# A change to a kernel

A Trainium2 kernel in raw Bass. Each change is traced through the code before it is run; then its result is given, and at the end why.

## The inputs

From the reference program:

~~~python
D_MODEL = 1024
BATCH = 1
SEQ = 128
DEPTH = 2
DEC_BATCH = 1
DEC_SEQ = 1024
PAST_LEN = 128
GRID_W = 64
EPS = 1e-6
D_A = 512
SHORT_K = 3
EMB_DIM = 33
FILT_ORDER = 64
DECAY_TARGET = 1e-2
FAST_DECAY_PCT = 0.3
SLOW_DECAY_PCT = 1.5
MIN_DECAY = math.log(DECAY_TARGET) / SLOW_DECAY_PCT
MAX_DECAY = math.log(DECAY_TARGET) / FAST_DECAY_PCT
N_HEADS_B = 8
Q_RANK = 256
KV_RANK = 256
NOPE_DIM = 64
ROPE_DIM = 32
V_DIM = 64
ROPE_BASE = 10000.0
D_B = N_HEADS_B * V_DIM
QK_DIM = NOPE_DIM + ROPE_DIM
ATTN_SCALE = 1.0 / math.sqrt(QK_DIM)
Q_BLOCK = 128
D_C = 1024
N_GROUPS_C = 8
G_C = D_C // N_GROUPS_C
N_EVEN = (DEPTH + 1) // 2
N_ODD = DEPTH // 2
IN_E = 4 * D_A + Q_RANK + KV_RANK + ROPE_DIM + D_B
SPLIT_E = [3 * D_A, 4 * D_A, 4 * D_A + Q_RANK, 4 * D_A + Q_RANK + KV_RANK, 4 * D_A + Q_RANK + KV_RANK + ROPE_DIM]
kernel_name = 'hybrid_hyena_mla_fnet_prefix_step'
~~~

The reference program's inputs, by name, type and shape:

~~~text
x_prompt: float32 [1, 128, 1024]
x_sample: float32 [1, 1024, 1024]
c: float32 [1, 1024]
cache_ckv: float32 [1, 1, 128, 256]
cache_krope: float32 [1, 1, 128, 32]
c_ctx: float32 [1024]
norm_g: float32 [2, 1024]
w_mod: float32 [2, 1024, 3072]
b_mod: float32 [2, 3072]
w_in_e: float32 [1, 1024, 3104]
conv_w: float32 [1, 3, 1536]
conv_b: float32 [1, 1536]
filt_w1: float32 [1, 33, 64]
filt_b1: float32 [1, 64]
filt_w2: float32 [1, 64, 64]
filt_b2: float32 [1, 64]
filt_w3: float32 [1, 64, 1024]
hyena_skip: float32 [1, 512]
q_norm_g: float32 [1, 256]
kv_norm_g: float32 [1, 256]
w_uq: float32 [1, 256, 768]
w_ukv: float32 [1, 256, 1024]
w_out_e: float32 [1, 1024, 1024]
w_in_o: float32 [1, 1024, 2048]
fnet_w: float32 [1, 8, 128, 128]
w_out_o: float32 [1, 1024, 1024]
final_g: float32 [1024]
~~~

## The kernel

This version passes the check below. Parts that the changes do not touch are left out, as marked.

~~~python
import math
from contextlib import ExitStack
import numpy as np
import concourse.bass as bass
from concourse import mybir
F32 = mybir.dt.float32
F32R = mybir.dt.float32r
ALU = mybir.AluOpType
ACT = mybir.ActivationFunctionType
P = 128
D = 1024
KT = D // P
LS, LP = 1024, 128
TOK = LS + LP
NT = TOK // P
PROMPT = NT - 1
# ... lines 17 to 20 left out
CA = DA // P
# ... lines 22 to 24 left out
HEADS, NOPE, ROPE, VD, RANK = 8, 64, 32, 64, 256
# ... lines 26 to 34 left out
GROUPS = 8
FQ = HALF // 2 + 2
LAT = 2 * RANK + ROPE
R_BMOD, R_NG, R_CW, R_CB, R_SKIP, R_ALL = 0, 48, 64, 100, 112, 116
# ... lines 39 to 42 left out
def build(nc, T):
    ctx = ExitStack()
    with ctx:
# ... lines 46 to 55 left out
        def split(ap, a):
            return ap.rearrange("p (a b) -> p a b", a=a)
        H, H_r = sb("H", 18432, True)
        H2 = 9216
        SCR, SCR_r = sb("SCR", 9600, True)
        WR, WR_r = sb("WR", 5120, True)
        KV, KV_r = sb("KV", 12544, True)
        WX, WX_r = sb("WX", 1024, True)
        KR_, VR = KV[:, 0:7424], KV[:, 7424:12544]
        bank = ctx.enter_context(nc.psum_tensor("bank", [P, 8, 512], F32))
        def banks(b, n, lo, hi):
            return bank[:, b:b + n, :].rearrange("p a n -> p (a n)")[:, lo:hi]
        ident = sb("ident", P)
        ones = sb("ones", P)
# ... lines 70 to 73 left out
        modc = split(sb("modc", 96)[:, :], 48)
        gsc = split(sb("gsc", 32)[:, :], 16)
# ... lines 76 to 89 left out
        ssq = sb("ssq", 3 * NT)
        rstd = sb("rstd", 3 * NT)
# ... lines 92 to 95 left out
        nmax = sb("nmax", 2)
        rsum = sb("rsum", 2)
        rinv = sb("rinv", 2)
# ... lines 99 to 105 stand in the diff
        zz = H[:, H2:H2 + NK * 4 * DA].rearrange("p (k q n) -> p k q n", k=NK, q=4)
# ... lines 107 to 118 stand in the diff
        ga = SCR[:, 3 * TOK:4 * TOK]
        gb = SCR[:, 4 * TOK:5 * TOK]
        f_z = KR_[:, 4864:4864 + TOK]
        f_x = KR_[:, 6144:6144 + TOK]
        f_r = KR_[:, 0:TOK]
        f_h = [split(SCR[:, 1024 * i:1024 * (i + 1)], 2) for i in range(2)]
# ... lines 125 to 131 left out
        ti = [split(m, 4) for m in (WR[:, 0:2048], WR[:, 2048:4096], SCR[:, 0:2048], SCR[:, 2048:4096])]
        qT = [SCR[:, TOK * i:TOK * (i + 1)] for i in range(2)]
        px = [SCR[:, TOK * (2 + i):TOK * (3 + i)] for i in range(2)]
        pT = [split(SCR[:, TOK * (4 + i):TOK * (5 + i)], NT) for i in range(2)]
        sgate = SCR[:, TOK * 6:TOK * 7]
        vpair = split(SCR[:, TOK * 7:TOK * 7 + 10 * P], 10)
# ... lines 138 to 146 stand in the diff
        xg_in = [SCR[:, 4096 + TOK * (2 + i):4096 + TOK * (3 + i)] for i in range(2)]
        w_v = split(WR[:, 0:1024], 2)
        w_q = [split(WR[:, 1024 + 256 * i:1280 + 256 * i], 2) for i in range(2)]
        w_k = [split(WR[:, 1536 + 128 * i:1664 + 128 * i], 2) for i in range(2)]
        rtmp = WR[:, 1792:2176]
# ... lines 152 to 159 stand in the diff
        vall = split(VR[:, :], 10)
        uT = VR[:, 0:TOK]
        sg = VR[:, TOK:2 * TOK]
# ... lines 163 to 170 stand in the diff
        tl = KR_[:, 0:16 * FQ].rearrange("p (n q k) -> p n q k", n=NK, q=4)
        cd = split(KR_[:, 4128:4644], 2)
        tt = split(KR_[:, 4644:5676], 4)
        yt = KR_[:, 5676:6828]
        cg = KR_[:, 6828:7084]
        tlp = split(KR_[:, 7084:7340], 2)
# ... lines 177 to 181 left out
        x_in = sems("x_in", NT)
        x_sq, x_rs, x_n = sem("x_sq"), sem("x_rs"), sem("x_n")
        x_T, h_full, h_hi, h_lo = sem("x_T"), sem("h_full"), sem("h_hi"), sem("h_lo")
# ... lines 185 to 200 left out
        wv_in, wq_in, v_all_mm, v_all_cp = sem("wv_in"), sems("wq_in", 2), sem("v_all_mm"), sem("v_all_cp")
        dg_made, dg_mm, gb_cp = sem("dg_made"), sem("dg_mm"), sem("gb_cp")
        pj_mm, pj_q, pj_k = sem("pj_mm"), sem("pj_q"), sem("pj_k")
        v_pair, pads_made = sem("v_pair"), sem("pads_made")
# ... lines 205 to 207 left out
        wo_in, wo_his, wo_los = sems("wo_in", 2), sem("wo_his"), sem("wo_los")
        y_his, y_los = sem("y_his"), sem("y_los")
        uw_his, uw_los, gw_his, gw_los = sem("uw_his"), sem("uw_los"), sem("gw_his"), sem("gw_los")
        g_mm, g_add = sem("g_mm"), sem("g_add")
        tl_in = sem("tl_in")
        ow_in, fw_in = sems("ow_in", 2), sem("fw_in")
        csw_mm, csw_cp, u_mm, u_cp, gt_mm, gt_cp = (sem(n) for n in ("csw_mm", "csw_cp", "u_mm", "u_cp", "gt_mm", "gt_cp"))
        ab_mm, ab_e, ab_o = sem("ab_mm"), sem("ab_e"), sem("ab_o")
        y_mm, cd_cp, y_rel, y_done = sem("y_mm"), sem("cd_cp"), sem("y_rel"), sem("y_done")
# ... lines 217 to 238 left out
        def _(sp):
# ... lines 240 to 245 left out
            for t in range(NT):
                src = T["x_prompt"] if t == PROMPT else T["x_sample"][t * P:(t + 1) * P, :]
# ... lines 248 to 250 left out
            with sp.Fori(1, 3) as i:
                for s in range(4):
                    src = T["w_mod"][bass.ds(i * 4 + s, 1)].rearrange("a p k n -> p a k n")
# ... lines 254 to 270 left out
            def w_load(j, ahead, used, c):
                src = T["w_in"][j, ahead:CA][bass.ds(c, 1)].rearrange("a p k n -> p a k n")
# ... lines 273 to 280 left out
            for a, b in ((0, 6), (6, 7), (7, 8)):
                sp.dma_start(decay[a] if b == a + 1 else WR[:, 2048:5120], T["decay"][:, a:b, :].rearrange("p t n -> p (t n)")).then_inc(dec_in, 16)
            sp.wait_ge(d_mm, 5 * CA - 1)
            sp.dma_start(decay[PROMPT], T["decay"][:, PROMPT, :]).then_inc(dec_in, 16)
# ... lines 285 to 312 left out
            for h in range(2):
                sp.dma_start(wo_raw[0][:, :, 512 * h:512 * (h + 1)], T["w_oe"][:, :, 512 * h:512 * (h + 1)]).then_inc(wo_in[h], 16)
            with sp.Fori(1, HEADS // 2) as i:
                for s in range(2):
                    sp.wait_ge(pj_mm, i * 14 + (7 * s - 7))
                    sp.dma_start(w_q[s].unsqueeze(1), T["w_q"][bass.ds(i * 2 + s, 1)].rearrange("a p k n -> p a k n")).then_inc(wq_in[s], 16)
                    sp.dma_start(w_k[s].unsqueeze(1), T["w_k"][bass.ds(i * 2 + s, 1)].rearrange("a p k n -> p a k n")).then_inc(wq_in[s], 16)
# ... lines 320 to 338 stand in the diff
                    sp.dma_start(o_raw[j].unsqueeze(1), T["w_io"][j, bass.ds(i, 1)].rearrange("a p k n -> p a k n")).then_inc(ow_in[j], 16)
                    if j == 0:
                        sp.wait_ge(csw_mm, i)
                        sp.dma_start(fw.unsqueeze(1), T["fnet_w"][bass.ds(i, 1)].rearrange("a p n -> p a n")).then_inc(fw_in, 16)
            sp.wait_ge(gt_mm, GROUPS)
            for h in range(2):
                sp.dma_start(wo_raw[1][:, :, 512 * h:512 * (h + 1)], T["w_oo"][:, :, 512 * h:512 * (h + 1)]).then_inc(wo_in[h], 16)
            sp.wait_ge(y_done, GROUPS + 1)
            for t in range(NT):
                sp.dma_start(xo[:, t, :], T["sp_1"][t]).then_inc(x_in[t], 16)
            sp.dma_start(fgb, T["final_g"].partition_broadcast(P)).then_inc(fg_in, 16)
            for t in range(NT):
                sp.wait_ge(out_ready, t + 1)
                dst = T["y_prompt"] if t == PROMPT else T["y_sample"][t * P:(t + 1) * P, :]
                sp.dma_start(dst, xo[:, t, :]).then_inc(st_out, 16)
# ... lines 354 to 356 left out
        def _(pe):
# ... lines 358 to 366 left out
            nc.tensor.transpose(bank[:, 7, P:P + 16], cond_rows[0:16, :], ident[0:16, 0:16]).then_inc(vec_T, 1)
# ... lines 368 to 375 left out
            pe.sem_inc(mr_cp, 4)
            with pe.Fori(0, 3) as i:
                for s in range(4):
                    pe.wait_ge(wm_in[s], i * 16 + 16)
                    pe.wait_ge(mr_cp, i * 4 + (s + 1))
                    product(bank[0:2, s, :], [(cond[:, k, :], wm[s][:, k, :]) for k in range(KT)]).then_inc(wm_used, 1)
            pe.wait_ge(mr_cp, 16)
# ... lines 383 to 401 stand in the diff
            for j in range(2):
                last = nc.tensor.transpose(bank[:, 6, j * P:(j + 1) * P], ckc[:, j * P:(j + 1) * P], ident[:, :])
            last.then_inc(l_T, 1)
# ... lines 405 to 427 left out
            for s in (d_rel[3], d_rel[4], v_rel6, v_rel7):
                pe.sem_inc(s, 1)
# ... lines 430 to 516 left out
            inverse(1, (2, 3))
            for c in range(2, CA):
                pe.wait_ge(i_done, c - 1)
# ... lines 520 to 536 stand in the diff
            with pe.Fori(0, HEADS // 2) as i:
                for s in range(2):
                    def project(s, steps):
                        for n in steps:
# ... lines 541 to 548 left out
                            wt, src, m = (w_q[s], cqT, P) if n < 3 else (w_k[s], keysT, NOPE)
                            a = KS3 * (n % 3) if n < 6 else KEYS
                            w = KS3 if n < 6 else P
                            product(bank[0:m, (3, 4, 5, 1, 0, 2, 3)[n], 0:w], [(wt[:, k, 0:m], src[:, k, a:a + w]) for k in range(2)]).then_inc(pj_mm, 1)
# ... lines 553 to 606 left out
                    if s == 0:
                        project(1, range(3, 5))
                    outputs(NT - 1)
# ... lines 610 to 644 stand in the diff
                    last = nc.tensor.matmul(bank[:, 7, q * P:(q + 1) * P], cg[:, q * P:(q + 1) * P], fw[:, :], start=True, stop=True)
# ... lines 646 to 656 stand in the diff
                    if n >= 2:
                        pe.wait_ge(*((ab_e, g * 3 + n // 2) if n % 2 == 0 else (ab_o, g * 2 + 1)))
                    for m_ in range(2 if n < 4 else 1):
                        t = 2 * n + m_
                        if t < PROMPT:
                            odd, q = divmod(t, NK)
# ... lines 663 to 666 left out
                    last.then_inc(ab_mm, 1)
                pe.wait_ge(ab_e, g * 3 + 3)
                pe.wait_ge(ab_o, g * 2 + 2)
# ... lines 670 to 675 stand in the diff
        def _(act):
            act.wait_ge(vec_T, 1)
            nc.scalar.activation(cond.rearrange("p k g -> p g k"), split(bank[:, 7, P:P + 16], 2), ACT.Silu).then_inc(cond_made, 1)
# ... lines 679 to 703 stand in the diff
                    nc.scalar.copy(y_sl[l][t % 2][0], y_in[l][:, :, t * P:(t + 1) * P]).then_inc(y_his, 1)
# ... lines 705 to 721 stand in the diff
                for s in range(4):
# ... lines 723 to 729 stand in the diff
                    act.wait_ge(d_mm, (c - (j < 3)) * 5 + (used + 1))
                nc.scalar.copy(w_hi[j % 3], w_raw[j % 3]).then_inc(w_his, 1)
            act.wait_ge(l_T, 1)
            nc.scalar.copy(keysT[:, :, 0:P], split(bank[:, 6, 0:2 * P], 2)).then_inc(l_cp, 1)
            for t in range(NT + 1):
                if t < NT:
# ... lines 736 to 738 left out
                    for j in range(2):
                        last = nc.scalar.activation(junk_l[j], bank[:, 2 * (t % 2) + j, 0:RANK], ACT.Square,
                                                    accum_out=ssq2[:, 2 * t + j:2 * t + j + 1])
                    last.then_inc(l_sq, 1)
                if t:
                    act.wait_ge(l_T, t + 1)
                    src = bank[:, 4 + (t - 1) % 2, :].rearrange("p (a k n) -> p a k n", a=2, k=2)
                    nc.scalar.copy(cqT[:, :, (t - 1) * P:t * P], src[:, 0])
                    nc.scalar.copy(keysT[:, :, t * P:(t + 1) * P], src[:, 1]).then_inc(l_cp, 1)
# ... lines 748 to 750 left out
            nc.scalar.copy(kT[1][64:96, :], bank[0:ROPE, 0:3, :].rearrange("p a n -> p (a n)")[:, 0:ALLKEYS]).then_inc(kr_cp, 1)
# ... lines 752 to 754 left out
            for s in (sp_v, sp_x, sp_g):
                act.sem_inc(s, 16)
            def hyena_input(c, last):
                for j, (dst, m0) in enumerate(((u1, 4), (vt, 8), (x0, 0))):
# ... lines 759 to 769 left out
                    nc.scalar.activation(split(dst, 3), bank[:, 3 * (j % 2):3 * (j % 2) + 3, 0:T3], ACT.Identity, scale=col[:, bass.ds(c + (R_CW + 12 + m0), 1)],
                                         bias=col[:, bass.ds(c + (R_CB + m0), 1)]).then_inc(d_mid, 1)
# ... lines 772 to 797 left out
            nc.scalar.copy(split(norm_rows, 2), bank[0:1, 6:8, :]).then_inc(nrm_cp, 1)
            for kt in range(NK):
# ... lines 800 to 805 left out
                nc.scalar.copy(ks, bank[:, 0:4, :]).then_inc(k_cp, 1)
                act.wait_ge(v_mm, kt + 1)
                nc.scalar.copy(vs, bank[:, 4:8, :]).then_inc(v_cp, 1)
# ... lines 809 to 811 left out
            nc.scalar.copy(vs[:, 0:2, :], bank[:, 2:4, :]).then_inc(k_cp, 1)
            for t in range(10):
                act.wait_ge(v_all_mm, t + 1)
                nc.scalar.copy(vall[:, t, :], bank[:, 6 + t % 2, :]).then_inc(v_all_cp, 1)
            with act.Fori(0, HEADS // 2) as i:
                def keys(s):
                    for n in range(4):
                        act.wait_ge(pj_mm, i * 14 + (7 * s + 4 + n))
                        a, w = KS3 * n, KS3 if n < 3 else P
                        nc.scalar.copy(kT[s][0:NOPE, a:a + w], bank[0:NOPE, (1, 0, 2, 3)[n], 0:w]).then_inc(pj_k, 1)
                keys(0)
                for s in range(2):
                    def exps(t):
                        act.wait_ge(s_max, i * 18 + (9 * s + t + 1))
                        b0 = 3 * (t % 2)
                        src, dst = (bank[:, b0:b0 + 3, 0:KS3], split(px[t % 2], 3)) if t < PROMPT else (bank[:, b0, 0:P], px[t % 2][:, 0:P])
                        nc.scalar.activation(dst, src, ACT.Exp, scale=SCALE, bias=nmax[:, t % 2:t % 2 + 1],
                                             accum_out=rsum[:, t % 2:t % 2 + 1]).then_inc(s_exp, 1)
                    exps(0)
                    for t in range(NT):
# ... lines 832 to 834 left out
                        if t < PROMPT:
                            nc.scalar.copy(pT[t % 2][:, 0:7, :].rearrange("p a n -> p (a n)"), banks(6, 2, 0, 7 * P)).then_inc(pt_cp_a, 1)
                            exps(t + 1)
                        else:
                            nc.scalar.copy(pT[t % 2][:, 0, :], bank[:, 6, 0:P]).then_inc(pt_cp_a, 1)
# ... lines 840 to 860 stand in the diff
                    o_split_hi(0, g + 1)
                act.wait_ge(gt_mm, g + 1)
                act.wait_ge(y_done, g + 1)
                nc.scalar.activation(split(sg, 3), bank[:, 3:6, 0:T3], ACT.Silu).then_inc(gt_cp, 1)
                for n in (1, 3):
                    act.wait_ge(ab_mm, g * 5 + (n + 1))
                    nc.scalar.copy(ab[:, 2 * n:2 * n + 2, :], split(bank[:, 7, :], 2)).then_inc(ab_o, 1)
                if not last:
                    o_split_hi(1, g + 1)
# ... lines 870 to 880 stand in the diff
            tscal, stt, tt_ = nc.vector.tensor_scalar, nc.vector.scalar_tensor_tensor, nc.vector.tensor_tensor
            dve.wait_ge(vec_T, 1)
            dve.wait_ge(cond_made, 1)
            link(nc.vector.tensor_copy(col[:, :], bank[:, 7, 0:R_ALL]))
            def modulation():
                dve.wait_ge(mod_T, 1)
                nc.vector.tensor_tensor(modc, split(bank[:, 0, 0:96], 48), col[:, R_BMOD:R_BMOD + 48].unsqueeze(2).broadcast_to([P, 48, 2]),
                                        ALU.add).then_inc(mod_made, 1)
# ... lines 889 to 894 left out
            for n in range(2):
                dve.wait_ge(f_mm, n + 1)
                link(tscal(f_x[0:FO, :], banks(4, 3, 0, TOK)[0:FO], fb[0:FO, n:n + 1], None, ALU.add))
                link(tscal(f_r[0:FO, :], f_x[0:FO, :], 1.0 / (2 * math.pi), MAGIC, ALU.mult, ALU.add))
                link(tscal(f_r[0:FO, :], f_r[0:FO, :], MAGIC, None, ALU.subtract))
                link(stt(f_x[0:FO, :], f_r[0:FO, :], -TWO_PI_HI, f_x[0:FO, :], ALU.mult, ALU.add))
                link(stt(f_x[0:FO, :], f_r[0:FO, :], -TWO_PI_LO, f_x[0:FO, :], ALU.mult, ALU.add))
                tscal(f_x[0:FO, :], f_x[0:FO, :], PI_IN, -PI_IN, ALU.min, ALU.max).then_inc(f_red, 1)
            def normalise(l, dst, src):
# ... lines 904 to 926 stand in the diff
                if t >= 2:
                    dve.wait_ge(l_T, t)
# ... lines 929 to 944 left out
            tt_(krr[:, 1:9, :], krr[:, 1:9, :], krs, ALU.add).then_inc(kr_rot, 1)
            def w_split_lo(j, c):
                dve.wait_ge(w_his, c * 5 + (j + 1))
                tt_(w_lo[j % 3], w_raw[j % 3], w_hi[j % 3].bitcast(F32), ALU.subtract).then_inc(w_los, 1)
            def tap(dst, b, w, right):
                d, ps, r = split(dst, 3), bank[:, b:b + 3, 0:T3], int(right)
                add = lambda o, i: stt(o, i, w, o, ALU.mult, ALU.add)
# ... lines 952 to 959 left out
            def hyena_input(c, final):
                link.loop(c, 3)
                for j, (dst, m0) in enumerate(((u1, 4), (vt, 8), (x0, 0))):
# ... lines 963 to 966 left out
                    if j == 1:
                        dve.wait_ge(d_rel[1], c + 1)
                        tt_(vt, vt, u1, ALU.mult).then_inc(v_ready, 1)
# ... lines 970 to 982 left out
            for t in range(NT):
# ... lines 984 to 989 left out
                tt_(f, bank[:, b:b + 2, :], decay[t].unsqueeze(1).broadcast_to([P, 2, DA]), ALU.mult).then_inc(fh_made, 1)
                dve.wait_ge(fh_made, t + 1)
                if t in (0, PROMPT):
                    dve.wait_ge(fh_mag, t + 1)
                    nc.vector.memset(f[0:1, 1, :], 0.0).then_inc(fh_zero, 1)
                    dve.wait_ge(fh_zero, 1 + t // PROMPT)
                tt_(sd[:, t, 1, :], f[:, 0, :], f[:, 1, :], ALU.subtract).then_inc(sd_diff, 1)
            dve.wait_ge(nrm_T, 1)
            nc.vector.reciprocal(rnorm[:, :], bank[:, 7, 0:2 * CA]).then_inc(nrm_made, 1)
            for kt in range(NK):
# ... lines 1000 to 1009 left out
                tt_(zz[:, kt, 2:4, :], kp[:, 0::2, :], kp[:, 1::2, :], ALU.subtract).then_inc(z_made, 1)
# ... lines 1011 to 1015 left out
            tt_(yp[:, 1, :], kp[:, 2, :], kp[:, 3, :], ALU.add).then_inc(z_made, 1)
            for c in range(CA):
# ... lines 1018 to 1020 left out
                link(tscal(vf, vf, col[:, R_SKIP + c:R_SKIP + c + 1], None, ALU.mult))
                dve.wait_ge(i_mm, c + 1)
                for odd in range(2):
# ... lines 1024 to 1042 stand in the diff
                def queries(s):
                    for n in range(3):
                        dve.wait_ge(pj_mm, i * 14 + (7 * s + 1 + n))
# ... lines 1046 to 1054 left out
                        tt_(qT[s][64:96, a:a + w], qT[s][64:96, a:a + w], rtmp[64:96, 0:w], ALU.add).then_inc(pj_q, 1)
                queries(0)
                for s in range(2):
                    def maxima(t):
                        dve.wait_ge(s_mm, i * 18 + (9 * s + t + 1))
                        b0, m = 3 * (t % 2), t % 2
                        src = bank[:, b0:b0 + 3, 0:KS3] if t < PROMPT else bank[:, b0, 0:P]
                        link(nc.vector.tensor_reduce(amax[:, m:m + 1], src, mybir.AxisListType.XY if t < PROMPT else mybir.AxisListType.X, ALU.max))
                        tscal(nmax[:, m:m + 1], amax[:, m:m + 1], -SCALE, None, ALU.mult).then_inc(s_max, 1)
                    def norm(t):
# ... lines 1065 to 1067 left out
                        tscal(px[m][:, 0:w], px[m][:, 0:w], rinv[:, m:m + 1], None, ALU.mult).then_inc(p_norm, 1)
                    def outputs(t):
                        dve.wait_ge(o_mm, i * 18 + (9 * s + t + 2))
                        r, a = slice(s * VD, (s + 1) * VD), t * P
                        tt_(yT[r, bass.ds(i + CA, 1), a:a + P].rearrange("p a n -> p (a n)"), bank[r, 5 - 3 * (t % 2), KS3:KS3 + P], sgate[r, a:a + P], ALU.mult).then_inc(o_cp, 1)
# ... lines 1073 to 1090 left out
            def out_los(l):
                def y_lo(t):
                    if t >= 2:
                        dve.wait_ge(g_mm, NT * l + t - 1)
                    dve.wait_ge(y_his, NT * l + t + 1)
                    hi, lo = y_sl[l][t % 2]
# ... lines 1097 to 1135 stand in the diff
                    dve.wait_ge(ab_mm, g * 5 + (n + 1))
                    w = 2 if n < 4 else 1
                    nc.vector.tensor_copy(ab[:, 2 * n:2 * n + w, :], split(bank[:, 6, 0:256 * w], w)).then_inc(ab_e, 1)
                if not final:
                    o_split_lo(1, g + 1)
                dve.wait_ge(cd_cp, g + 1)
                for q in range(2):
                    tt_(tt[:, 2 * q, :], bank[:, q, 0:FQ], cd[:, q, :], ALU.add)
                    last = tt_(tt[:, 2 * q + 1, :], bank[:, q, 0:FQ], cd[:, q, :], ALU.subtract)
                link(last)
                tt_(y1T[:, bass.ds(g, 1), LS:TOK].rearrange("p a n -> p (a n)"), bank[:, 7, 0:P], sg[:, LS:TOK], ALU.mult).then_inc(y_rel, 1)
                n = HALF // 2
                tt_(yt[:, 0:n + 1], tt[:, 0, 0:n + 1], tt[:, 2, 0:n + 1], ALU.add)
                tt_(yt[:, 2 * n:n:-1], tt[:, 1, 0:n], tt[:, 3, 0:n], ALU.subtract)
# ... lines 1150 to 1158 stand in the diff
            for t in range(NT):
                dve.wait_ge(x_rs, 2 * NT + t + 1)
                stt(xo[:, t, :], xo[:, t, :], rstd[:, 2 * NT + t:2 * NT + t + 1], fgb, ALU.mult, ALU.mult).then_inc(out_ready, 1)
        @block.gpsimd
        def _(pool):
            link = Chain(pool, pool_done)
# ... lines 1165 to 1167 left out
            nc.gpsimd.memset(ones[:, :], 1.0).then_inc(consts_made, 1)
# ... lines 1169 to 1173 left out
            def row_norms(l):
                for t in range(NT):
                    a = NT * l + t
                    pool.wait_ge(x_sq, a + 1)
                    inverse_root(rstd[:, a:a + 1], ssq[:, a:a + 1], D, 1).then_inc(x_rs, 1)
# ... lines 1179 to 1182 left out
            for t in range(NT):
                pool.wait_ge(fh_made, t + 1)
                if t in (0, PROMPT):
                    pool.wait_ge(fh_zero, 1 + t // PROMPT)
                nc.gpsimd.tensor_tensor(sd[:, t, 0, :], f_h[t % 2][:, 0, :], f_h[t % 2][:, 1, :], ALU.add).then_inc(sd_made, 1)
            pool.wait_ge(sp_g, 16 * (CA + 1))
            for kt in range(NK):
                pool.wait_ge(k_cp, kt + 1)
                nc.gpsimd.tensor_tensor(kp[:, 0:2, :], ks[:, 0:2, :], ks[:, 2:4, :], ALU.add)
                nc.gpsimd.tensor_tensor(kp[:, 2:4, :], ks[:, 0:2, :], ks[:, 2:4, :], ALU.subtract).then_inc(kp_made, 1)
# ... lines 1193 to 1195 left out
            pool.sem_inc(pads_made, 1)
            row_norms(1)
            row_norms(2)
def tables():
    f = np.float32
    out = {}
    def positions(L):
# ... lines 1203 to 1207 left out
        lo, hi = math.log(1e-2) / 1.5, math.log(1e-2) / 0.3
# ... lines 1209 to 1275 left out
def kernel(**inputs):
# ... lines 1277 to 1280 left out
    T = {n: nc.dram_tensor(f"{n}_in", a.shape, F32, kind="ExternalInput").ap() for n, a in arrays.items()}
    for n, shape in OUTS.items():
        T[n] = nc.dram_tensor(f"{n}_out", shape, F32, kind="ExternalOutput").ap()
    for n in SPILLS:
        T[n] = nc.dram_tensor(f"{n}_rows", (CA, P, TOK), F32, kind="Internal").ap()
    T["sp_1"] = nc.dram_tensor("sp_1_rows", (NT, P, D), F32, kind="Internal").ap()
# ... lines 1287 to 1290 left out
~~~

## The check

Each version is built for the chip and then run in the instruction-level simulator with its race detector on. The run must end, and the outputs must be finite and agree with the reference within bounds. A version can fail by a data race, a semaphore race, a deadlock, NaN or inf, wrong values, a read of memory that it has not written, or a refusal by the build. The simulator fills memory that was never written with NaN and refuses most reads of bytes that still belong to an earlier tile. The race detector takes semaphore waits and drains, with what follows from them, as order. Queue order serves between TensorE's matmuls and transposes, except in the row-tile case below; on another engine it does not order a compute instruction's write after an earlier compute instruction's read, whatever the distance. It also counts as data races, when nothing orders them, two engines on one PSUM bank and 32-partition quadrant, reads included; two matmuls from different row tiles of one tiling mode into one bank and quadrant; and two Pool instructions in which different Q7 cores both read or both write the same 16 partitions, the cores being counted from each operand's start partition. A wait on an engine's compute instruction covers its earlier compute instructions. Most reads of SBUF or PSUM bytes last written under another tensor's name are refused, padding included.

## Change 1, to the kernel above

~~~diff
--- before.py
+++ after.py
@@ -99,7 +99,7 @@
         wm = [split(H[:, 4096 * i:4096 * (i + 1)], KT) for i in range(4)]
         mod_rows = KR_[64:66, 0:6 * D]
         hT = [split(H_r[:, a:a + KT * TOK], KT) for a in (0, H2)]
-        h_tmp = [[KR_[:, a + 512 * i:a + 512 * (i + 1)] for i in range(4)] for a in (0, 4132)]
+        h_tmp = [KR_[:, 512 * i:512 * (i + 1)] for i in range(4)]
         w_lat_raw = split(VR[:, 0:KT * LAT], KT)
         w_lat = [split(WR_r[:, 768:5120], KT), split(KV_r[:, 7424:7424 + KT * LAT], KT)]
         sd = H[:, 0:NT * 2 * DA].rearrange("p (t s n) -> p t s n", t=NT, s=2)
@@ -107,12 +107,14 @@
         yT = split(H[:, 0:KT * TOK], KT)
         y1T = split(SCR[:, 0:KT * TOK], KT)
         wo_raw = [split(H[:, a:a + KT * D], KT) for a in (H2, 0)]
-        wo = [[split(KV_r[:, 0:KT * D], KT), split(H_r[:, H2:H2 + KT * D], KT)],
-              [split(H_r[:, KT * D:2 * KT * D], KT), split(H_r[:, 0:KT * D], KT)]]
+        wo_hi = [[KV_r[:, D * k:D * (k + 1)] for k in range(KT)], [H_r[:, D * k:D * (k + 1)] for k in range(KT, 2 * KT)]]
+        wo_lo = [[SCR_r[:, 4096 + D * k:4096 + D * (k + 1)] for k in range(5)] + [WX_r[:, :], WR_r[:, 0:D], WR_r[:, D:2 * D]],
+                 [H_r[:, D * k:D * (k + 1)] for k in range(KT)]]
         y_in = [yT, y1T]
         y_sl = [[[split(m[:, a + 2048 * i + 1024 * j:a + 2048 * i + 1024 * (j + 1)], KT) for j in range(2)] for i in range(2)]
                 for m, a in ((KV_r, KT * D), (WR_r, 0))]
         xs = split(SCR[:, 0:NT * D], NT)
+        xr = [SCR[:, D * i:D * (i + 1)] for i in range(4)]
         u1 = SCR[:, 0:TOK]
         vt = SCR[:, TOK:2 * TOK]
         x0 = SCR[:, 2 * TOK:3 * TOK]
@@ -138,9 +140,9 @@
         w_raw = [split(SCR[:, 5 * TOK + 1024 * i:5 * TOK + 1024 * (i + 1)], KT) for i in range(3)]
         w_lo = [split(SCR_r[:, 5 * TOK + 1024 * i:5 * TOK + 1024 * (i + 1)], KT) for i in range(3)]
         w_hi = [split(m, KT) for m in (WX_r[:, :], WR_r[:, 0:1024], WR_r[:, 1024:2048])]
-        o_raw = [split(WR[:, 1024 * i:1024 * (i + 1)], KT) for i in range(2)]
-        o_lo = [split(WR_r[:, 1024 * i:1024 * (i + 1)], KT) for i in range(2)]
-        o_hi = [split(WR_r[:, 1024 * i:1024 * (i + 1)], KT) for i in (2, 3)]
+        o_raw = [split(WR[:, 1024 * i:1024 * (i + 1)], KT) for i in (0, 2)]
+        o_lo = [split(WR_r[:, 1024 * i:1024 * (i + 1)], KT) for i in (0, 2)]
+        o_hi = [split(WR_r[:, 1024 * i:1024 * (i + 1)], KT) for i in (1, 3)]
         decay = [WR[:, 2048 + DA * t:2048 + DA * (t + 1)] for t in range(6)] + [VR[:, 4608:5120], SCR[:, 8832:8832 + DA], WX[:, 0:DA]]
         tf = [WR[:, 2048 * i:2048 * (i + 1)].rearrange("p (q n k) -> p q n k", q=4, n=NK) for i in range(2)]
         vf_in = [SCR[:, 4096 + TOK * i:4096 + TOK * (i + 1)] for i in range(2)]
@@ -152,8 +154,8 @@
         fw = WR[:, 4096:4224]
         csw = WR[:, 4224:4480]
         gateb = split(LATS[:, :], 2)
-        diag = split(WR[:, 4608:5120], 4)
-        junk = [[m[:, a + 1024 * i:a + 1024 * (i + 1)] for i in range(2)] for m, a in ((H, 16384), (WR, 2048), (H, 16384))]
+        diag = [[WR[:, 4608:5120], m] for m in (WR[:, 4096:4608], VR[:, 4608:5120])]
+        junk = [H[:, 16384 + 1024 * i:16384 + 1024 * (i + 1)] for i in range(2)]
         junk_l = [SCR[:, 256 * i:256 * (i + 1)] for i in range(2)]
         ckc = VR[:, 4352:4608]
         vtm = split(VR[:, 0:NT * DA], NT)
@@ -163,8 +165,6 @@
         ab = split(VR[:, 2304:4608], NT)
         xo = split(KV[:, 0:NT * D], NT)
         fgb = KV[:, 9216:10240]
-        x_res = [xs, xo]
-        gy = [[m[:, a + 1024 * i:a + 1024 * (i + 1)] for i in range(2)] for m, a in ((WR, 0), (KV, 10240))]
         cqT = split(KR_[:, 0:2304], 2)
         keysT = split(KR_[:, 2304:4864], 2)
         kT = [KR_[:, 4864 + 1280 * i:6144 + 1280 * i] for i in range(2)]
@@ -320,19 +320,23 @@
                 sp.wait_ge(o_cp, i * 18 + 1)
                 sp.dma_start(sgate.unsqueeze(1), T["sp_g"][bass.ds(i, 1)].rearrange("a p n -> p a n")).then_inc(sg_in, 16)
             sp.wait_ge(o_cp, NT * HEADS + 1)
-            for t in range(NT):
+            def x_load(t):
                 src = T["x_prompt"] if t == PROMPT else T["x_sample"][t * P:(t + 1) * P, :]
-                sp.dma_start(xs[:, t, :], src).then_inc(x_in[t], 16)
+                sp.dma_start(xr[t % 4], src).then_inc(x_in[t], 16)
+            for t in range(4):
+                x_load(t)
+            sp.dma_start(o_raw[1], T["w_io"][1, 0]).then_inc(ow_in[1], 16)
+            sp.dma_start(fw, T["fnet_w"][0]).then_inc(fw_in, 16)
             for t in range(NT):
                 sp.wait_ge(g_add, t + 1)
-                sp.dma_start(T["sp_1"][t], xs[:, t, :]).then_inc(x_in[t], 16)
+                sp.dma_start(T["sp_1"][t], xr[t % 4]).then_inc(x_in[t], 16)
+                if 4 <= t + 3 < NT:
+                    sp.wait_ge(h_lo, 24 + t)
+                    x_load(t + 3)
             sp.wait_ge(g_mm, NT)
+            sp.dma_start(o_raw[0], T["w_io"][0, 0]).then_inc(ow_in[0], 16)
             for d, s in ((tl, T["tl"]), (cg, T["cg"]), (tlp, T["tlp"])):
                 sp.dma_start(d, s).then_inc(tl_in, 16)
-            sp.wait_ge(x_sq, 2 * NT)
-            for j in range(2):
-                sp.dma_start(o_raw[j], T["w_io"][j, 0]).then_inc(ow_in[j], 16)
-            sp.dma_start(fw, T["fnet_w"][0]).then_inc(fw_in, 16)
             with sp.Fori(1, GROUPS) as i:
                 for j in range(2):
                     sp.wait_ge((u_mm, gt_mm)[j], i)
@@ -383,19 +387,19 @@
             for n in range(48):
                 last = nc.tensor.transpose(bank[:, 0, 2 * n:2 * n + 2], mod_rows[:, n * P:(n + 1) * P], ident[64:66, 64:66])
             last.then_inc(mod_T, 1)
-            def layer_input_T(l, src):
+            def layer_input_T():
                 e = 0
                 for ch, (_, width) in enumerate(CHUNKS):
                     tiles = range(4 * ch, 4 * ch + width // P)
-                    pe.wait_ge(x_n, NT * l + tiles[-1] + 1)
+                    pe.wait_ge(x_n, tiles[-1] + 1)
                     for k in range(KT):
                         if e >= 6:
-                            pe.wait_ge(h_full, 24 * l + e - 5)
+                            pe.wait_ge(h_full, e - 5)
                         for n, t in enumerate(tiles):
-                            last = nc.tensor.transpose(bank[:, 1 + e % 6, n * P:(n + 1) * P], src[:, t, k * P:(k + 1) * P], ident[:, :])
+                            last = nc.tensor.transpose(bank[:, 1 + e % 6, n * P:(n + 1) * P], xs[:, t, k * P:(k + 1) * P], ident[:, :])
                         last.then_inc(x_T, 1)
                         e += 1
-            layer_input_T(0, xs)
+            layer_input_T()
             pe.wait_ge(h_lo, 24)
             pe.wait_ge(wl_lo, 1)
             pe.wait_ge(ckc_in, 16)
@@ -520,17 +524,17 @@
                 inverse(c, range(NK))
             pe.wait_ge(i_done, CA)
             pe.wait_ge(wv_in, 16)
+            def gate_row(l, n, b):
+                pe.wait_ge(dg_made, 4 * l + n + 1)
+                nc.tensor.matmul(bank[:, b, :], ones[:, :], diag[l][n % 2], start=True, stop=True).then_inc(dg_mm, 1)
             for t in range(10):
                 if t >= 2:
                     pe.wait_ge(v_all_cp, t - 1)
                 product(bank[:, 6 + t % 2, :], [(keysT[:, k, t * P:(t + 1) * P], w_v[:, k, :]) for k in range(2)]).then_inc(v_all_mm, 1)
+                if t % 2 and t < 8:
+                    gate_row(0, t // 2, t // 2)
             pe.wait_ge(v_all_cp, 10)
-            def gate_rows(l):
-                for n in range(4):
-                    pe.wait_ge(dg_made, 4 * l + n + 1)
-                    nc.tensor.matmul(bank[:, 6, :], ones[:, :], diag.rearrange("p a b -> p (a b)"), start=True, stop=True).then_inc(dg_mm, 1)
-                pe.wait_ge(gb_cp, 4 * l + 4)
-            gate_rows(0)
+            pe.wait_ge(gb_cp, 4)
             pe.wait_ge(pads_made, 1)
             for m in (pt_cp_a, o_cp, o_mm):
                 pe.sem_inc(m, 1)
@@ -610,35 +614,46 @@
                     if s == 0:
                         project(1, range(5, 7))
             pe.wait_ge(o_cp, NT * HEADS + 1)
+            def next_input_T(t):
+                pe.wait_ge(x_n, NT + t + 1)
+                if t >= 2:
+                    pe.wait_ge(h_full, 24 + t - 1)
+                for k in range(KT):
+                    last = nc.tensor.transpose(bank[:, 6 - 2 * (t % 2) + k // 4, k % 4 * P:(k % 4 + 1) * P], xr[t % 4][:, k * P:(k + 1) * P], ident[:, :])
+                last.then_inc(x_T, 1)
             def out_product(l):
                 for t in range(NT):
                     if t >= 2:
                         pe.wait_ge(g_add, NT * l + t - 1)
+                        pe.wait_ge(x_sq, NT * (l + 1) + t - 1)
                     pe.wait_ge(y_los, NT * l + t + 1)
                     for j in range(2):
                         for k in range(KT):
-                            if t == 0 and k % 2 == 0:
-                                pe.wait_ge(wo_los, 8 * l + 4 * j + k // 2 + 1)
-                            for a, b in ((0, 0), (0, 1), (1, 0)):
-                                last = nc.tensor.matmul(bank[:, 2 * (t % 2) + j, :], y_sl[l][t % 2][a][:, k, :], wo[l][b][:, k, j * 512:(j + 1) * 512],
-                                                        start=(k == 0 and a == b), stop=(k == KT - 1 and a == 1))
+                            if t == 0:
+                                pe.wait_ge(wo_los, 16 * l + 8 * j + k + 1)
+                            for a, w in ((0, wo_hi), (0, wo_lo), (1, wo_hi)):
+                                last = nc.tensor.matmul(bank[:, 2 * (t % 2) + j, :], y_sl[l][t % 2][a][:, k, :], w[l][k][:, j * 512:(j + 1) * 512],
+                                                        start=(k == 0 and a == 0 and w is wo_hi), stop=(k == KT - 1 and a == 1))
                     last.then_inc(g_mm, 1)
+                    if l == 0 and t:
+                        next_input_T(t - 1)
             out_product(0)
-            pe.wait_ge(g_add, NT)
-            gate_rows(1)
-            layer_input_T(1, xs)
-            pe.wait_ge(h_lo, 48)
-            pe.wait_ge(tl_in, 48)
-            pe.sem_inc(gt_cp, 1)
-            pe.sem_inc(y_rel, 1)
-            pe.sem_inc(y_done, 1)
-            with pe.Fori(0, GROUPS) as g:
+            for m in (gt_cp, y_rel, y_done):
+                pe.sem_inc(m, 1)
+            def fourier(g, first=False, final=False):
                 def third(j, n):
+                    if first:
+                        pe.wait_ge(h_lo, 24 + 3 * n + 3)
                     return product3(bank[:, 3 * j + n, 0:T3], [([m[j][:, k, :] for m in (o_hi, o_lo)],
                                                                 [m[:, k, T3 * n:T3 * (n + 1)] for m in hT]) for k in range(KT)])
                 pe.wait_ge(gw_los, g + 1)
                 pe.wait_ge(gt_cp, g + 1)
                 third(1, 0)
+                if first:
+                    pe.wait_ge(h_full, 24 + NT - 1)
+                    third(1, 1)
+                if first:
+                    pe.wait_ge(tl_in, 48)
                 pe.wait_ge(fw_in, g * 16 + 16)
                 pe.wait_ge(y_rel, g + 1)
                 for q in range(2):
@@ -646,11 +661,25 @@
                 last.then_inc(csw_mm, 1)
                 pe.wait_ge(uw_los, g + 1)
                 for n in range(3):
+                    if first and n == 2:
+                        pe.wait_ge(csw_cp, 1)
+                        next_input_T(PROMPT)
                     last = third(0, n)
                 last.then_inc(u_mm, 1)
+                if final:
+                    pe.wait_ge(csw_cp, g + 1)
+                    gate_row(1, 0, 6)
+                    gate_row(1, 1, 7)
                 for n in (1, 2):
-                    last = third(1, n)
+                    if not (first and n == 1):
+                        last = third(1, n)
+                    if final and n == 1:
+                        for m in (2, 3):
+                            pe.wait_ge(gb_cp, 4 + m - 1)
+                            gate_row(1, m, 4 + m)
                 last.then_inc(gt_mm, 1)
+                if final:
+                    pe.wait_ge(gb_cp, 8)
                 pe.wait_ge(u_cp, g + 1)
                 pe.wait_ge(csw_cp, g + 1)
                 for n in range(5):
@@ -670,6 +699,10 @@
                 for q in range(4):
                     product(bank[:, (0, 1, 2, 6)[q], 0:FQ], [(ab[:, n + NK * (q // 2), (q % 2) * P:(q % 2 + 1) * P], tl[:, n, q, :]) for n in range(NK)])
                 product(bank[:, 7, 0:P], [(ab[:, PROMPT, q * P:(q + 1) * P], tlp[:, q, :]) for q in range(2)]).then_inc(y_mm, 1)
+            fourier(0, first=True)
+            with pe.Fori(1, GROUPS - 1) as g:
+                fourier(g)
+            fourier(GROUPS - 1, final=True)
             pe.wait_ge(y_rel, GROUPS + 1)
             out_product(1)
         @block.scalar
@@ -679,25 +712,35 @@
             for n in range(2):
                 act.wait_ge(f_red, n + 1)
                 nc.scalar.activation(f_z[0:FO, :], f_x[0:FO, :], ACT.Sin).then_inc(f_sin, 1)
-            def square(l, t, src):
-                if t >= 2:
-                    act.wait_ge(x_sq, NT * l + t - 1)
-                nc.scalar.activation(junk[l][t % 2], src[:, t, :], ACT.Square, accum_out=ssq[:, NT * l + t:NT * l + t + 1]).then_inc(x_sq, 1)
-            def layer_input(l):
+            def square(l, t, src, dump):
+                nc.scalar.activation(dump, src, ACT.Square, accum_out=ssq[:, NT * l + t:NT * l + t + 1]).then_inc(x_sq, 1)
+            def layer_input():
                 for e in range(24):
                     ch, k = divmod(e, KT)
                     a, w = CHUNKS[ch]
                     grp = ch // 2
-                    act.wait_ge(x_T, 24 * l + e + 1)
+                    act.wait_ge(x_T, e + 1)
                     if e >= 4:
-                        act.wait_ge(h_lo, 24 * l + e - 3)
-                    tmp = h_tmp[l][e % 4][:, 0:w]
-                    nc.scalar.activation(tmp, bank[:, 1 + e % 6, 0:w], ACT.Identity, scale=gsc[:, 8 * l + k, grp:grp + 1],
-                                         bias=modc[:, 24 * l + k, grp:grp + 1]).then_inc(h_full, 1)
+                        act.wait_ge(h_lo, e - 3)
+                    tmp = h_tmp[e % 4][:, 0:w]
+                    nc.scalar.activation(tmp, bank[:, 1 + e % 6, 0:w], ACT.Identity, scale=gsc[:, k, grp:grp + 1],
+                                         bias=modc[:, k, grp:grp + 1]).then_inc(h_full, 1)
                     if e % 2 == 0:
-                        act.wait_ge(h_full, 24 * l + e + 1)
+                        act.wait_ge(h_full, e + 1)
                         nc.scalar.copy(hT[0][:, k, a:a + w], tmp).then_inc(h_hi, 1)
-            def out_his(l, squares_of):
+            def next_input(t):
+                grp = int(t == PROMPT)
+                act.wait_ge(x_T, 24 + t + 1)
+                for k in range(KT):
+                    last = nc.scalar.activation(xr[t % 4][:, k * P:(k + 1) * P], bank[:, 6 - 2 * (t % 2) + k // 4, k % 4 * P:(k % 4 + 1) * P], ACT.Identity,
+                                                scale=gsc[:, 8 + k, grp:grp + 1], bias=modc[:, 24 + k, grp:grp + 1])
+                last.then_inc(h_full, 1)
+                act.wait_ge(h_full, 24 + t + 1)
+                nc.scalar.copy(hT[0][:, :, t * P:(t + 1) * P], split(xr[t % 4], KT)).then_inc(h_hi, 1)
+            def o_split_hi(j, g):
+                act.wait_ge(ow_in[j], g * 16 + 16)
+                nc.scalar.copy(o_hi[j], o_raw[j]).then_inc((uw_his, gw_his)[j], 1)
+            def out_his(l):
                 def y_hi(t):
                     if t >= 2:
                         act.wait_ge(g_mm, NT * l + t - 1)
@@ -705,17 +748,25 @@
                 y_hi(0)
                 for h in range(2):
                     act.wait_ge(wo_in[h], 16 * l + 16)
-                    for k in range(0, KT, 2):
-                        nc.scalar.copy(wo[l][0][:, k:k + 2, 512 * h:512 * (h + 1)], wo_raw[l][:, k:k + 2, 512 * h:512 * (h + 1)]).then_inc(wo_his, 1)
+                    for k in range(KT):
+                        nc.scalar.copy(wo_hi[l][k][:, 512 * h:512 * (h + 1)], wo_raw[l][:, k, 512 * h:512 * (h + 1)]).then_inc(wo_his, 1)
                     if h == 0:
                         y_hi(1)
                 for t in range(NT):
                     if t + 2 < NT:
                         y_hi(t + 2)
-                    squares_of(t)
+                    if l == 0 and t:
+                        next_input(t - 1)
+                    if l == 0 and t == 4:
+                        o_split_hi(1, 0)
+                    act.wait_ge(g_add, NT * l + t + 1)
+                    b = 2 * (t % 2)
+                    square(l + 1, t, split((xr[t % 4], xo[:, t, :])[l], 2), bank[:, b:b + 2, :])
             for t in range(NT):
                 act.wait_ge(x_in[t], 16)
-                square(0, t, xs)
+                if t >= 2:
+                    act.wait_ge(x_sq, t - 1)
+                square(0, t, xs[:, t, :], junk[t % 2])
             act.wait_ge(wlat_in, 16)
             nc.scalar.copy(w_lat[0], w_lat_raw).then_inc(wl_hi, 1)
             with act.Fori(0, 3) as i:
@@ -723,7 +774,7 @@
                     act.wait_ge(wm_used, i * 4 + (s + 1))
                     nc.scalar.copy(mod_rows[:, bass.ds(i * 2048 + s * 512, 512)], bank[0:2, s, :]).then_inc(mr_cp, 1)
             act.wait_ge(mod_made, 2)
-            layer_input(0)
+            layer_input()
             def w_split_hi(j, c, used):
                 act.wait_ge(wr_in[j], c * 16 + 16)
                 if j >= 3 or used == 3:
@@ -840,21 +891,13 @@
                     if s == 0:
                         keys(1)
             act.wait_ge(o_cp, NT * HEADS + 1)
-            def residual_square(l, src):
-                def f(t):
-                    act.wait_ge(g_add, NT * l + t + 1)
-                    square(l + 1, t, src)
-                return f
-            out_his(0, residual_square(0, xs))
-            layer_input(1)
-            def o_split_hi(j, g):
-                act.wait_ge(ow_in[j], g * 16 + 16)
-                nc.scalar.copy(o_hi[j], o_raw[j]).then_inc((uw_his, gw_his)[j], 1)
-            o_split_hi(1, 0)
+            out_his(0)
             o_split_hi(0, 0)
-            def fourier(g, last):
+            def fourier(g, first=False, last=False):
                 act.wait_ge(csw_mm, g + 1)
                 nc.scalar.copy(csw[:, :], bank[:, 7, 0:256]).then_inc(csw_cp, 1)
+                if first:
+                    next_input(PROMPT)
                 act.wait_ge(u_mm, g + 1)
                 nc.scalar.copy(split(uT, 3), bank[:, 0:3, 0:T3]).then_inc(u_cp, 1)
                 if not last:
@@ -870,11 +913,12 @@
                 act.wait_ge(y_mm, g + 1)
                 nc.scalar.copy(cd[:, 0, :], bank[:, 2, 0:FQ])
                 nc.scalar.copy(cd[:, 1, :], bank[:, 6, 0:FQ]).then_inc(cd_cp, 1)
-            with act.Fori(0, GROUPS - 1) as g:
-                fourier(g, False)
-            fourier(GROUPS - 1, True)
+            fourier(0, first=True)
+            with act.Fori(1, GROUPS - 1) as g:
+                fourier(g)
+            fourier(GROUPS - 1, last=True)
             act.wait_ge(y_done, GROUPS + 1)
-            out_his(1, residual_square(1, xo))
+            out_his(1)
         @block.vector
         def _(dve):
             link = Chain(dve, dve_done)
@@ -904,23 +948,23 @@
                 for t in range(NT):
                     dve.wait_ge(x_rs, NT * l + t + 1)
                     tscal(dst[:, t, :], src[:, t, :], rstd[:, NT * l + t:NT * l + t + 1], None, ALU.mult).then_inc(x_n, 1)
-            def layer_input(l):
+            def layer_input():
                 for e in range(24):
                     ch, k = divmod(e, KT)
                     a, w = CHUNKS[ch]
-                    tmp = h_tmp[l][e % 4][:, 0:w]
+                    tmp = h_tmp[e % 4][:, 0:w]
                     if e % 2:
-                        dve.wait_ge(h_full, 24 * l + e + 1)
+                        dve.wait_ge(h_full, e + 1)
                         link(nc.vector.tensor_copy(hT[0][:, k, a:a + w], tmp))
                     else:
-                        dve.wait_ge(h_hi, 12 * l + e // 2 + 1)
+                        dve.wait_ge(h_hi, e // 2 + 1)
                     tt_(hT[1][:, k, a:a + w], tmp, hT[0][:, k, a:a + w].bitcast(F32), ALU.subtract).then_inc(h_lo, 1)
             dve.wait_ge(wl_hi, 1)
             tt_(w_lat[1], w_lat_raw, w_lat[0].bitcast(F32), ALU.subtract).then_inc(wl_lo, 1)
             normalise(0, xs, xs)
             modulation()
             dve.wait_ge(mod_made, 2)
-            layer_input(0)
+            layer_input()
             dve.wait_ge(small_in, 16 * 5)
             for t in range(NT):
                 dve.wait_ge(l_rs, t + 1)
@@ -1024,19 +1068,23 @@
                     stt(vf[:, odd:LS:2], bank[:, 4 - 4 * s + odd, :], rnorm[:, c:c + 1], vf[:, odd:LS:2], ALU.mult, ALU.add)
                 link(stt(vf[:, LS:TOK], bank[:, 4 - 4 * s + 2, 0:P], rnorm[:, CA + c:CA + c + 1], vf[:, LS:TOK], ALU.mult, ALU.add))
                 tt_(yT[:, c, :], vf, xg_in[s], ALU.mult).then_inc(i_done, 1)
-            def gate_rows(l):
-                for n in range(4):
-                    grp, h = divmod(n, 2)
-                    if n:
-                        dve.wait_ge(dg_mm, 4 * l + n)
-                    for a in range(4):
-                        last = tscal(diag[:, a, :], ident[:, :], modc[:, 24 * l + 16 + 4 * h + a, grp:grp + 1], None, ALU.mult)
-                    last.then_inc(dg_made, 1)
-                    dve.wait_ge(dg_mm, 4 * l + n + 1)
-                    nc.vector.tensor_copy(gateb[:, grp, h * 512:(h + 1) * 512], bank[:, 6, :]).then_inc(gb_cp, 1)
+            def gate_diag(l, n):
+                if n >= 2:
+                    dve.wait_ge(dg_mm, 4 * l + n - 1)
+                for a in range(4):
+                    last = tscal(diag[l][n % 2][:, a * P:(a + 1) * P], ident[:, :], modc[:, 24 * l + 16 + 4 * (n % 2) + a, n // 2:n // 2 + 1], None, ALU.mult)
+                last.then_inc(dg_made, 1)
+            def gate_rows(l, b):
+                for n in range(6):
+                    if n >= 2:
+                        dve.wait_ge(dg_mm, 4 * l + n - 1)
+                        nc.vector.tensor_copy(gateb[:, (n - 2) // 2, n % 2 * 512:(n % 2 + 1) * 512], bank[:, b[n - 2], :]).then_inc(gb_cp, 1)
+                    if n < 4:
+                        gate_diag(l, n)
             dve.wait_ge(i_done, CA)
             dve.wait_ge(st_state, 32)
-            gate_rows(0)
+            gate_rows(0, range(4))
+            dve.wait_ge(v_all_cp, 10)
             with dve.Fori(0, HEADS // 2) as i:
                 link.loop(i, 2 * (3 + 2 * NT))
                 nc.vector.tensor_copy(vpair, vall[:, :, bass.ds(i * P, P)]).then_inc(v_pair, 1)
@@ -1097,39 +1145,46 @@
                     tt_(lo, y_in[l][:, :, t * P:(t + 1) * P], hi.bitcast(F32), ALU.subtract).then_inc(y_los, 1)
                 y_lo(0)
                 for h in range(2):
-                    for k in range(0, KT, 2):
-                        dve.wait_ge(wo_his, 8 * l + 4 * h + k // 2 + 1)
+                    for k in range(KT):
+                        dve.wait_ge(wo_his, 16 * l + 8 * h + k + 1)
                         a = 512 * h
-                        hi, lo = wo[l]
-                        tt_(lo[:, k:k + 2, a:a + 512], wo_raw[l][:, k:k + 2, a:a + 512], hi[:, k:k + 2, a:a + 512].bitcast(F32), ALU.subtract).then_inc(wo_los, 1)
+                        tt_(wo_lo[l][k][:, a:a + 512], wo_raw[l][:, k, a:a + 512], wo_hi[l][k][:, a:a + 512].bitcast(F32), ALU.subtract).then_inc(wo_los, 1)
                     if h == 0:
                         y_lo(1)
-                x = x_res[l]
                 for t in range(NT):
+                    x = (xr[t % 4], xo[:, t, :])[l]
                     if t + 2 < NT:
                         y_lo(t + 2)
                     grp = int(t == PROMPT)
                     dve.wait_ge(x_in[t], 32 * (l + 1))
                     dve.wait_ge(g_mm, NT * l + t + 1)
                     b = 2 * (t % 2)
-                    g_y = gy[l][t % 2]
-                    link(tt_(split(g_y, 2), bank[:, b:b + 2, :], split(gateb[:, grp, :], 2), ALU.mult))
-                    tt_(x[:, t, :], x[:, t, :], g_y, ALU.add).then_inc(g_add, 1)
-            out_los(0)
-            dve.wait_ge(g_add, NT)
-            gate_rows(1)
-            for t in range(NT):
-                dve.wait_ge(x_rs, NT + t + 1)
-                dve.wait_ge(x_in[t], 48)
-                tscal(xs[:, t, :], xs[:, t, :], rstd[:, NT + t:NT + t + 1], None, ALU.mult).then_inc(x_n, 1)
-            layer_input(1)
+                    y = bank[:, b:b + 2, :]
+                    link(tt_(y, y, split(gateb[:, grp, :], 2), ALU.mult))
+                    tt_(split(x, 2), split(x, 2), y, ALU.add).then_inc(g_add, 1)
+                    if l == 0:
+                        if t:
+                            next_lo(t - 1)
+                        if t == 4:
+                            o_split_lo(1, 0)
+                        dve.wait_ge(x_rs, NT + t + 1)
+                        dve.wait_ge(x_in[t], 48)
+                        tscal(x, x, rstd[:, NT + t:NT + t + 1], None, ALU.mult).then_inc(x_n, 1)
+            def next_lo(t):
+                dve.wait_ge(h_hi, 12 + t + 1)
+                a = slice(t * P, (t + 1) * P)
+                tt_(hT[1][:, :, a], split(xr[t % 4], KT), hT[0][:, :, a].bitcast(F32), ALU.subtract).then_inc(h_lo, 1)
             def o_split_lo(j, g):
                 dve.wait_ge((uw_his, gw_his)[j], g + 1)
                 tt_(o_lo[j], o_raw[j], o_hi[j].bitcast(F32), ALU.subtract).then_inc((uw_los, gw_los)[j], 1)
-            o_split_lo(1, 0)
+            out_los(0)
             o_split_lo(0, 0)
-            def fourier(g, final):
+            def fourier(g, first=False, final=False):
                 link.loop(g, 2)
+                if first:
+                    next_lo(PROMPT)
+                if final:
+                    gate_rows(1, (6, 7, 6, 7))
                 if not final:
                     o_split_lo(0, g + 1)
                 for n in (0, 2, 4):
@@ -1150,9 +1205,10 @@
                 tt_(yt[:, 2 * n + 1:3 * n + 1], tt[:, 1, 1:n + 1], tt[:, 3, 1:n + 1], ALU.add)
                 link(tt_(yt[:, 4 * n - 1:3 * n:-1], tt[:, 0, 1:n], tt[:, 2, 1:n], ALU.subtract))
                 tt_(y1T[:, bass.ds(g, 1), 0:LS].rearrange("p a n -> p (a n)"), yt[:, 0:LS], sg[:, 0:LS], ALU.mult).then_inc(y_done, 1)
-            with dve.Fori(0, GROUPS - 1) as g:
-                fourier(g, False)
-            fourier(GROUPS - 1, True)
+            fourier(0, first=True)
+            with dve.Fori(1, GROUPS - 1) as g:
+                fourier(g)
+            fourier(GROUPS - 1, final=True)
             link.end(GROUPS)
             out_los(1)
             dve.wait_ge(fg_in, 16)
~~~

### Trace

1. Hunks in order.
- `h_tmp` becomes one list in `KR_[0:2048]`.
- `wo_hi[0]` is `KV[0:8192]`; `wo_lo[0]` is `SCR[4096:9216]`, `WX`, `WR[0:2048]`; `xr` is four slots in `SCR[0:4096]`.
- `o_raw`/`o_lo` sit at WR 0 and 2048, `o_hi` at WR 1024 and 3072.
- `diag` gets two buffers: `WR[4608:5120]`, then `WR[4096:4608]` (l=0) or `VR[4608:5120]` (l=1); `gy` goes.
- SP: rotating `xr` loads, `o_raw[1]` and `fw` loaded early, the `x_sq` wait removed.
- PE: `gate_row` into banks 0–3 and 6/7, `next_input_T` into banks 6,7/4,5, `fourier` peeled with first/final parts.
- ACT: `next_input`; `square` dumps into PSUM.
- DVE: double-buffered `gate_rows`, gating in place in PSUM, `next_lo`.

2. Layout. `wo_raw[0]` is `H[9216:17408]`; `hT[1]` is `H[9216:18432]`. Does `next_lo(0)` overwrite `wo_raw[0]` early? It waits `h_hi` 13, which follows `x_T` 25, issued after `g_mm` 2 on PE, itself after `wo_los` 16 and so `wo_his` 16. Closed.
`hT[0]` overlays `yT`, both split by TOK. `next_input(t)` writes columns of tile t; `y_lo(t)` read them before `y_los`, which PE waited on before `x_T` 25+t. Ordered.
`wo_lo[0]` over `px`, `pT`, `sgate`, `vpair`, `w_v`, `w_q`, `rtmp`: DVE waits `wo_his`, which follows ACT's `o_cp` 73 wait. Ordered, given that `o_cp` 73 ends attention.

3. SP early loads. `o_raw[1]` = `WR[2048:3072]`, `o_hi[1]` = `WR[3072:4096]`, disjoint from `wo_lo[0]` in `WR[0:2048]`. `fw` = `WR[4096:4224]` overlays `diag[0][1]`, last read by `dg_mm` 4, before attention and `o_cp` 73. `o_raw[0]` = `WR[0:1024]`, `tl`, `cg`, `tlp` follow `g_mm` 9, the last read of `wo_lo[0]`, `wo_hi[0]` and `y_sl[0]`. `o_hi[0]` is written after `ow_in[0]` 16. All closed.

4. `xr` rotation. x_load(4) comes at t=1, after `h_lo` 25 = `next_lo(0)`, the last reader of `xr[0]`; that follows normalise(0), which waited `x_in[0]` 48 (spill done) and `x_rs` 10 (square done). x_load(8) at t=5 waits `h_lo` 29 = `next_lo(4)`. `x_in[t]`: 16 first load, 32 second, 48 spill, 64 reload for l=1 (`32*(l+1)`). The spill is issued after `g_add`, which waited 32, so counts cannot be mixed up.

5. Deadlock in the l=0 loop? DVE trip t: `g_add` t+1, `next_lo(t-1)` needs `h_hi` 12+t from ACT `next_input(t-1)`, needing `x_T` 24+t, needing `x_n` 9+t from DVE trip t-1. ACT `y_hi(t+2)` needs `g_mm` t+1. PE tile t+2 needs `x_sq` 9+t+1, ACT trip t, after `g_add` t+1. SP at t: spill(t), then `h_lo` 24+t comes from DVE trip t before its `x_in[t]` 48 wait. DVE needs x_load(t) from SP trip t-3. No cycle.

6. Banks 0–3 in `out_product`. DVE rewrites bank b, adds, increments `g_add`; ACT waits `g_add` and dumps the square into the same banks; PE at t+2 waits both `g_add` and `x_sq`. For l=1: `x_sq` 18+t-1 is square(2,t-2). The DVE ops have one PSUM input each (`y` once as input in the multiply), fp32 writes. `start` holds only for k=0, a=0, `wo_hi`. `wo_los` 16l+8j+k+1 matches 16 increments per layer.

7. `next_input_T(t)` banks: even t 6,7; odd t 4,5. For t≥2 it waits `h_full` 23+t = `next_input(t-2)`. ACT overwrites `xr` after `x_T`, which follows `x_n`. Sound.

8. `fourier(0, first)` on PE. `out_product(0)` ends with `next_input_T(7)` in banks 4,5. `third(1,0)` writes bank 3 after `h_lo` 27 and `gw_los` 1. Bank 3 was last used by tile 7 (b=2): ACT square(1,7), `x_sq` 17. Question: does PE have order to `x_sq` 17? PE's direct waits reach 16 (t=8). But `next_input_T(7)` waits `x_n` 17, after `x_rs` 17, after Pool's `x_sq` 17. Closed through the chain.
`third(1,1)` writes bank 4 after `h_full` 32 = `next_input(7)`, reading 4,5; `h_lo` 30 covers tokens 384–767 (tiles 3–5), T3 being 384 by the three-way split of 1152.
csw matmul into bank 7: last read by `next_input(6)`, `h_full` 31, covered.

9. `third(0,0)` into bank 0 and `third(0,1)` into bank 1: tile 8 (b=0) uses banks 0,1 for DVE `g_add` 9 and ACT square(1,8), `x_sq` 18. PE waits before: `uw_los` 1. DVE `o_split_lo(0,0)` comes after `out_los(0)`, whose last step waited `x_rs` 18, so `x_sq` 18. It also follows `uw_his` 1, which ACT issues after square(1,8). Closed by `pe.wait_ge(uw_los, g + 1)`.
`third(0,1)` needs `h_lo` 30. At n=2: `csw_cp` 1 frees bank 7, `next_input_T(8)` writes 6,7 after `h_full` 31 and `x_n` 18; then `h_lo` 33 comes from `next_lo(PROMPT)` at the top of DVE `fourier(0)`, via ACT `next_input(PROMPT)` after the csw copy. No cycle. Bank 2 is free as bank 3 was; `third(1,2)` bank 5 was released by `h_full` 32. The ab matmuls into 6,7 follow `h_lo` 33.

10. `csw` = `WR[4224:4480]` overlaps only `diag[0][1]`, long finished. `uT` over `vall`: after attention. `y1T` = `SCR[0:9216]` overlays `xr` and `wo_lo[0]`: DVE writes follow `next_lo(8)` and `cd_cp`, hence `y_mm`, all spills at 48, and `h_hi` 21. The `y_rel` write follows `link(last)`, which covers `next_lo(8)`'s read on the same engine.

11. `gate_row(0)`: t=1,3,5,7 give n=0..3, banks 0..3, after `i_done` CA. DVE: n=0,1 diag; n=2 waits `dg_mm` 1, copies bank 0 to `gateb[0, 0:512]`, rewrites diag[0] after `dg_mm` 1; n=3 waits `dg_mm` 2; n=4,5 copy `b[2]`, `b[3]` into group 1. Index `n % 2` equals `(n-2) % 2`; `modc` indices match grp=n//2, h=n%2. ACT meanwhile uses banks 6,7 only. The new `dve.wait_ge(v_all_cp, 10)` orders `vpair` after `vall`; PE waits `gb_cp` 4. Earlier users of `WR[4096:4608]` (`decay[4]`, `w_lat[0]`; `ti`, `tf` end at 4096) precede `i_done`; some of their waits are left out.

12. `gate_rows(1)` in the final group. `diag[1][1]` = `VR[4608:5120]` is past `ab` (ends 4608); `diag[1][0]` is clear of `csw`. PE: after `csw_cp` 8, rows 0,1 into banks 6,7. Bank 6 last reader: ACT `cd` copy of group 6, before the csw copy on ACT, so `csw_cp` 8 covers it; DVE's ab copies are covered by `ab_e`. m=2 waits `gb_cp` 5 (bank 6 copied), m=3 waits 6, banks 4+m = 6,7. `gb_cp` 8 precedes the ab matmuls. `gateb` rewrite versus l=0 reads on DVE: intervening `link` and `dg_mm` waits chain through PE after `uw_los`. DVE needs `dg_mm` 5, which needs PE progress depending only on group-6 DVE work. Fine.

13. Loops. `Fori(1, 7)` keeps the counts as functions of g. `link.loop(g, 2)` with python g=0 depends on `Chain`, whose code is left out; the number of links per group is unchanged at two, while links in `out_los(0)` stay one per tile.

14. Weighing. No traced access lacks an ordering, no cycle was found, and indices agree. The riskiest new access is `third(0,0)` writing bank 0 after ACT's PSUM dump of tile 8, closed by `pe.wait_ge(uw_los, g + 1)`. Remaining risk lies in omitted lines and `Chain`. The forecast is a pass.

Verdict before the run: it passes the check (chance of passing: 66 in 100).

### Result

The version passed the check.

## Why change 1 passed

A near version failed with a data race:

~~~text
RaceCondition: Single-core race (core 0)
READ(KV_55) without proper synchronization with prior op WRITE(KV_55) which is Activation instruction #191, but this READ is only synchronized with Activation instructions through #190.
Prior Instruction I-4621 : ACT TensorCopy wait:S[v_all_mm]>=7 out=[dt.float32@KV_55_set+10496:[[12544, 128], [1, 512]]] in=[dt.float32@bank_set+3072:[[4096, 128], [1, 512]]]  update:S[v_all_cp]++1
Current Instruction I-5619 : DVE TensorCopy out=[dt.float32@SCR_51_set+8064:[[9600, 128], [1, 1280]]] in=[dt.float32@KV_55_set:R[DVE_tmp_5626][[12544, 128], [512, 10], [1, 128]]]  update:S[v_pair]++1
~~~

From that version to this one:

~~~diff
--- before.py
+++ after.py
@@ -1085,4 +1085,5 @@
             dve.wait_ge(st_state, 32)
             gate_rows(0, range(4))
+            dve.wait_ge(v_all_cp, 10)
             with dve.Fori(0, HEADS // 2) as i:
                 link.loop(i, 2 * (3 + 2 * NT))
~~~

The tightest place is the first `vpair` copy: DVE's `tensor_copy(vpair, vall[:, :, bass.ds(i * P, P)])` reads all ten `vall` tiles that ACT writes, each with `.then_inc(v_all_cp, 1)`.

Before the change a chain ordered it. PE ran `gate_rows(0)` only after `pe.wait_ge(v_all_cp, 10)`, and DVE's last wait, `dg_mm` 4, inherited that order.

The change moves `gate_row(0, t // 2, t // 2)` into the loop at t=1,3,5,7. The last row follows `pe.wait_ge(v_all_cp, t - 1)` at t=7, count 6, so `dg_mm` 4 covers tiles 0 to 5 only.

The near version's message matches. I-4621 waits `v_all_mm`>=7 and writes `KV_55` offset 10496 = 7424 + 6·512, tile 6. I-5619 writes `SCR_51` offset 8064 = 7·1152, which is `vpair`, and is synchronized through Activation #190, one short of #191.

`dve.wait_ge(v_all_cp, 10)` restores the order directly. The deciding rule comes from the check and the message: only semaphore waits and drains, and what follows from them, order two engines. The Trainium skill, "Trainium Architecture — The Big Picture", calls unsynchronized access to the same memory a real hazard. The chip is not run.

The trace in hindsight. Step 11 decided it: it named `dve.wait_ge(v_all_cp, 10)` as ordering `vpair` after `vall`, without showing that the old chain now reaches only 6. Step 14 ranked another access riskiest.

False:
- Step 10, "`csw` = `WR[4224:4480]` overlaps only `diag[0][1]`": it also lies inside `decay[4]` (`WR[4096:4608]`) and `w_lat[0]` (`WR_r[:, 768:5120]`), overlaps that the change does not touch.
- Step 12, "PE progress depending only on group-6 DVE work": `gate_row(1, 0, 6)` also waits `dg_made` 5, which DVE gives in the final group itself; it is issued before DVE's wait on `dg_mm` 5, so no cycle arises.

Neither slip bears on the result.

Resting on left-out lines: step 2 (`o_cp` 73 ending attention), step 8 (`T3` as 384), step 11 (earlier users of `WR[4096:4608]`), step 13 (`Chain`). The pass settles these for the simulator only.

To carry over. When a producer is moved earlier than a wait that used to precede it, as `gate_row` moved ahead of `pe.wait_ge(v_all_cp, 10)`, recount which value the downstream engine still inherits through the chain, and check every read that relied on it.
